# A change to a kernel

A Trainium2 kernel in raw Bass. Each change is traced through the code before it is run; then its result is given, and at the end why.

## The inputs

From the reference program:

~~~python
D_MODEL = 1024
BATCH = 1
SEQ = 256
DEPTH = 2
F32 = jnp.float32
GRID_W = 64
CTX_LEN = 256
N_MIXERS = 2
N_MLSTM_LAYERS = (DEPTH + 1) // 2
N_DIFF_LAYERS = DEPTH // 2
EPS = 1e-6
M_HEADS = 4
M_HEAD_DIM = D_MODEL // M_HEADS
M_CONV_W = 5
M_CHUNK = 64
M_GATES = 4 * M_HEADS
M_IN = 4 * D_MODEL + M_GATES
D_HEADS = 8
D_HEAD_DIM = D_MODEL // (2 * D_HEADS)
D_V_DIM = 2 * D_HEAD_DIM
D_IN = 3 * D_MODEL
Q_BLOCK = 128
ROPE_BASE = 10000.0
ROPE_FREQS = D_HEAD_DIM // 4
N_GROUPS = 4
EXPERTS_PER_GROUP = 8
N_EXPERTS = N_GROUPS * EXPERTS_PER_GROUP
TOP_K = 2
D_EXPERT = 512
MOE_BLOCK = 128
kernel_name = 'hybrid_mlstm_diffattn_hmoe'
_drawn_inputs = setup_inputs
def setup_inputs(seed: int = 0) -> dict:
    key = jax.random.key(seed)
    ks = jax.random.split(key, 32)
    nrm = lambda k, shape, s: s * jax.random.normal(k, shape, F32)
    d = D_MODEL
    f_bias = jnp.tile(jnp.linspace(3.0, 6.0, M_HEADS), 2)[None]
    return {
        'x': nrm(ks[0], (BATCH, SEQ, d), 1.0),
        'c': nrm(ks[1], (BATCH, d), 1.0),
        'ctx': nrm(ks[2], (BATCH, CTX_LEN, d), 1.0),
        'c_ctx': nrm(ks[3], (d,), 1.0),
        'ada_w': nrm(ks[4], (DEPTH, d, 6 * d), 0.5 * d ** -0.5),
        'ada_b': nrm(ks[5], (DEPTH, 6 * d), 0.02),
        'norm1_g': 1.0 + nrm(ks[6], (DEPTH, d), 0.1),
        'norm2_g': 1.0 + nrm(ks[7], (DEPTH, d), 0.1),
        'm_w_in': nrm(ks[8], (N_MLSTM_LAYERS, d, M_IN), d ** -0.5),
        'm_conv_w': nrm(ks[9], (N_MLSTM_LAYERS, M_CONV_W, 2 * d), M_CONV_W ** -0.5),
        'm_conv_b': nrm(ks[10], (N_MLSTM_LAYERS, 2 * d), 0.02),
        'm_gate_b': jnp.concatenate([nrm(ks[11], (N_MLSTM_LAYERS, 2 * M_HEADS), 0.1),
                                     f_bias + nrm(ks[12], (N_MLSTM_LAYERS, 2 * M_HEADS), 0.01)], axis=-1),
        'm_out_g': 1.0 + nrm(ks[13], (N_MLSTM_LAYERS, d), 0.1),
        'm_w_out': nrm(ks[14], (N_MLSTM_LAYERS, d, d), d ** -0.5),
        'd_w_in': nrm(ks[15], (N_DIFF_LAYERS, d, D_IN), d ** -0.5),
        'd_q_g': 1.0 + nrm(ks[16], (N_DIFF_LAYERS, D_HEAD_DIM), 0.1),
        'd_k_g': 1.0 + nrm(ks[17], (N_DIFF_LAYERS, D_HEAD_DIM), 0.1),
        'd_lq1': nrm(ks[18], (N_DIFF_LAYERS, D_HEAD_DIM), 0.1),
        'd_lk1': nrm(ks[19], (N_DIFF_LAYERS, D_HEAD_DIM), 0.1),
        'd_lq2': nrm(ks[20], (N_DIFF_LAYERS, D_HEAD_DIM), 0.1),
        'd_lk2': nrm(ks[21], (N_DIFF_LAYERS, D_HEAD_DIM), 0.1),
        'd_sub_g': 1.0 + nrm(ks[22], (N_DIFF_LAYERS, D_V_DIM), 0.1),
        'd_w_out': nrm(ks[23], (N_DIFF_LAYERS, d, d), d ** -0.5),
        'r_grp_w': nrm(ks[24], (DEPTH, d, N_GROUPS), d ** -0.5),
        'r_grp_b': nrm(ks[25], (DEPTH, N_GROUPS), 0.01),
        'r_exp_w': nrm(ks[26], (DEPTH, d, N_EXPERTS), d ** -0.5),
        'r_exp_b': nrm(ks[27], (DEPTH, N_EXPERTS), 0.01),
        'e_w_gu': nrm(ks[28], (DEPTH, N_EXPERTS, d, 2 * D_EXPERT), d ** -0.5),
        'e_w_dn': nrm(ks[29], (DEPTH, N_EXPERTS, D_EXPERT, d), D_EXPERT ** -0.5),
    }
def setup_inputs(seed=0):
    import zlib
    import numpy as np
    out = dict(_drawn_inputs(seed))
    spreads = {}
    factors = {'m_conv_b': 8.0,
     'd_q_g': 3.934,
     'd_k_g': 4.108,
     'd_lq2': 5.287,
     'd_lk2': 4.321,
     'd_sub_g': 2.981,
     'r_grp_b': 6.91,
     'r_exp_b': 5.373}
    for name, (base, spread) in spreads.items():
        noise = np.random.default_rng([zlib.crc32(name.encode()), seed]).standard_normal(out[name].shape)
        drawn = base * np.exp(spread * noise) if base else spread * noise
        out[name] = jnp.asarray(drawn.astype(out[name].dtype))
    for name, factor in factors.items():
        out[name] = (out[name] * factor).astype(out[name].dtype)
    return out
~~~

## The kernel

This version passes the check below. Parts that the changes do not touch are left out, as marked.

~~~python
import math
from contextlib import ExitStack
import concourse.bass as bass
from concourse import mybir
from concourse.alu_op_type import AluOpType as ALU
F32 = mybir.dt.float32
I32 = mybir.dt.int32
U32 = mybir.dt.uint32
ACT = mybir.ActivationFunctionType
AX_X = mybir.AxisListType.X
P = 128
D = 1024
KT = D // P
NCTX, NLAT = 256, 256
TOK = NCTX + NLAT
TILES = TOK // P
LAT = [2, 3]
ALL = [0, 1, 2, 3]
# ... lines 19 to 23 left out
DH, DDH, DDV = 8, 64, 128
LAMBDA_INIT = 0.8 - 0.6 * math.exp(-0.3)
NG, NPG = 4, 8
NE = NG * NPG
# ... lines 28 to 34 stand in the diff
W_AT = [2 * SLOT + WCH, 2 * SLOT + GU, 3 * SLOT]
X_AT = 3 * SLOT + WCH
ARENA = X_AT + TILES * D
NW = 3
STREAM = [("ada", 0, c) for c in range(4)]
# ... lines 40 to 47 left out
AT = {key: n for n, key in enumerate(STREAM)}
class Chain:
    def __init__(self, sem):
        self.sem, self.n = sem, 0
    def link(self, eng, ins):
        ins.then_inc(self.sem, 1)
        self.n += 1
        eng.wait_ge(self.sem, self.n)
def bc(ap, shape):
    return ap.to_broadcast(shape)
def hybrid_backbone(nc, x, c, ctx, c_ctx, ada_w, ada_b, norm1_g, norm2_g, m_w_in, m_conv_w,
                    m_conv_b, m_gate_b, m_out_g, m_w_out, d_w_in, d_q_g, d_k_g, d_lq1, d_lk1,
                    d_lq2, d_lk2, d_sub_g, d_w_out, r_grp_w, r_grp_b, r_exp_w, r_exp_b,
                    e_w_gu, e_w_dn, rope, out, debug=None):
    stack = ExitStack()
    sb = lambda name, shape, dt=F32: stack.enter_context(nc.sbuf_tensor(name, shape, dt))
    own = []
    def sem(name):
        if not own:
            return stack.enter_context(nc.semaphore(name))
        own[-1].append(nc.alloc_semaphore(name=name))
        return own[-1][-1]
# ... lines 70 to 76 left out
    arena = sb("arena", [P, ARENA])
    bank = [stack.enter_context(nc.psum_tensor(f"bank{i}", [P, HALF], F32)) for i in range(8)]
# ... lines 79 to 86 left out
    gu_w = [region(s * SLOT, KT, D) for s in range(3)]
    dn_w = [region(s * SLOT + GU, DE // P, D) for s in range(3)]
# ... lines 89 to 91 left out
    h2T = region(W_AT[2], KT, TOK)
    S1 = sb("S1", [P, 2, D])
    S2 = sb("S2", [P, 2, D + 16])
    MASK = sb("MASK", [P, 3, HALF])
    ident = sb("ident", [P, P])
    upto = sb("upto", [P, P])
    after = sb("after", [P, P])
    before = sb("before", [P, P])
    ones = sb("ones", [P, P])
    veca, vecb, vecc = (region(i * P, P) for i in range(3))
    rowv = region(3 * P, HALF)[0:1, :]
    vT = sb("vT", [P, 3, P])
    modT = sb("modT", [P, 2, 6 * KT, 2])
    rw = sb("rw", [P, KT, 64])
    rowb = sb("rowb", [P, HALF])
    sc = sb("sc", [P, KT, 32])
    small = sb("small", [P, 640])
# ... lines 109 to 120 stand in the diff
    N1G, N2G, CONVB, CONVW = 0, 16, 32, 48
# ... lines 122 to 129 stand in the diff
        kind, *at = STREAM[n]
        src = ada_w[at[0]] if kind == "ada" else WSRC[kind]
        src = src[:, at[-1] * HALF:(at[-1] + 1) * HALF].rearrange("(k p) n -> p k n", p=P)
        if n >= NW:
            eng.wait_ge(w_used, n - NW + 1)
        eng.dma_start(wch[n % NW], src).then_inc(w_loaded[n % NW], 16)
    def chunk(eng, n):
        eng.wait_ge(w_loaded[n % NW], 16 * (n // NW + 1))
        return wch[n % NW]
    def load_rw(eng, layer):
        with nc.allow_non_contiguous_dma(reason="narrow router weights"):
            eng.dma_start(rw[:, :, 0:NG], r_grp_w[layer].rearrange("(k p) n -> p k n", p=P)).then_inc(rw_loaded, 16)
            eng.dma_start(rw[:, :, NG:NG + NE], r_exp_w[layer].rearrange("(k p) n -> p k n", p=P)).then_inc(rw_loaded, 16)
    ada_mm, ada_cp, ada_tr, ada_out = sem("ada_mm"), sem("ada_cp"), sem("ada_tr"), sem("ada_out")
    adas = small[:, 384:640].rearrange("p (b n) -> p b n", b=2)
    ADA = [n for n, key in enumerate(STREAM) if key[0] == "ada"]
    def ada_multiply(pe, n):
# ... lines 147 to 150 left out
        for k in range(KT):
            for q in range(4):
                last = pe.matmul(bank[6][32 * q:32 * q + 32, 0:P], sc[:, k, :],
                                 w[:, k, q * P:(q + 1) * P], start=(k == 0), stop=(k == KT - 1),
                                 skip_group_check=True)
        last.then_inc(ada_mm, 1)
    def ada_turn(pe, n):
# ... lines 158 to 161 left out
        pe.transpose(bank[7][:, 0:P], adas[:, i % 2, :],
                     ident[:]).then_inc(ada_tr, 1)
# ... lines 164 to 170 left out
    def ada_finish(dve, n):
        i = ADA.index(n)
        _, layer, ci = STREAM[n]
        dve.wait_ge(ada_tr, i + 1)
        turned = bank[7][:, 0:P].rearrange("p (q s) -> p q s", q=4)
        bias = vT[:, 0, layer * 48 + ci * 4:layer * 48 + ci * 4 + 4].unsqueeze(2)
        dve.tensor_tensor(modT[:, layer, ci * 4:ci * 4 + 4, :], turned[:, :, 0:2], bc(bias, [P, 4, 2]),
                          ALU.add).then_inc(ada_out, 1)
    @phase
# ... lines 180 to 186 stand in the diff
                sp.dma_start(vecc[0:8, :], m_out_g[0].rearrange("(r p) -> r p", p=P)).then_inc(vec, 16)
                sp.dma_start(vecc[8:16, :], c[0].rearrange("(r p) -> r p", p=P)).then_inc(vec, 16)
                sp.dma_start(vecc[16:24, :], c_ctx.rearrange("(r p) -> r p", p=P)).then_inc(vec, 16)
                sp.dma_start(vecc[24:25, :], d_sub_g).then_inc(vec, 16)
                sp.dma_start(veca[0:96, :], ada_b.rearrange("l (r p) -> (l r) p", p=P)).then_inc(vec, 16)
                for n in range(7):
                    load_chunk(sp, n)
            @block.scalar
            def _(act):
# ... lines 196 to 199 left out
                parts = [(GATE_B, m_gate_b)]
                for layer in range(2):
                    parts += [(GRP + 36 * layer, r_grp_b[layer:layer + 1, :]), (GRP + 36 * layer + NG, r_exp_b[layer:layer + 1, :])]
                parts += [(QG, d_q_g), (KG, d_k_g), (LQ, d_lq1), (LQ + DDH, d_lk1), (LQ + 2 * DDH, d_lq2), (LQ + 3 * DDH, d_lk2)]
                for at, src in parts:
# ... lines 205 to 223 stand in the diff
                sel(ident[:], ones[:], ALU.is_equal, 1, -1, 0.0).then_inc(const, 1)
                sel(upto[:], ones[:], ALU.is_ge, -1, 1, 0.0).then_inc(const, 1)
                sel(after[:], ones[:], ALU.is_ge, 1, -1, 0.0).then_inc(const, 1)
                sel(before[:], ones[:], ALU.is_gt, -1, 1, 0.0).then_inc(const, 1)
# ... lines 228 to 231 left out
                pool.iota(iot[:, 0:NE], pattern=[[-1, NE]], base=NE, channel_multiplier=0).then_inc(const, 1)
                pool.iota(iot[:, NE:NE + NBMAX], pattern=[[B, NBMAX]], base=B, channel_multiplier=0).then_inc(const, 1)
            @block.vector
            def _(dve):
                dve.memset(eps[:], EPS).then_inc(scr, 1)
                dve.memset(sc[:], 0.0).then_inc(scr, 1)
                dve.memset(rw[:], 0.0).then_inc(scr, 1)
                dve.wait_ge(const, 12)
                dve.tensor_copy(iof[:, 0:NE + NBMAX], iot[:, 0:NE + NBMAX]).then_inc(scr, 1)
                dve.wait_ge(scr, 4)
                dve.wait_ge(vt_t, 3)
                dve.tensor_copy(vT[:, 0, 0:96], bank[0][:, 0:96]).then_inc(vt_r, 1)
                dve.tensor_copy(vT[:, 1, :], bank[0][:, 128:256]).then_inc(vt_r, 1)
                dve.tensor_copy(vT[:, 2, 0:25], bank[0][:, 256:281]).then_inc(vt_r, 1)
                dve.wait_ge(vt_t, 4)
                dve.tensor_copy(rowb[:, 0:NROW], bank[1][:, 0:NROW]).then_inc(rb, 1)
                for n in range(4):
                    ada_copy(dve, n)
                    ada_finish(dve, n)
            @block.tensor
            def _(pe):
                pe.wait_ge(const, 3)
                pe.wait_ge(vec, 16 * 9)
                pe.transpose(bank[0][:, 0:96], veca[0:96, :], ident[0:96, 0:96]).then_inc(vt_t, 1)
                pe.transpose(bank[0][:, 128:256], vecb[:], ident[:]).then_inc(vt_t, 1)
                pe.transpose(bank[0][:, 256:281], vecc[0:25, :], ident[0:25, 0:25]).then_inc(vt_t, 1)
                pe.wait_ge(rowl, 16 * 11)
                pe.matmul(bank[1][:, 0:NROW], ones[0:1, :], rowv[0:1, 0:NROW], start=True, stop=True).then_inc(vt_t, 1)
                pe.wait_ge(scr, 6)
                for n in range(4):
                    ada_multiply(pe, n)
                    ada_turn(pe, n)
                    pe.sem_inc(w_used, 1)
    @phase
    def norm(layer, which, tiles, dst, extra_sync=None):
# ... lines 267 to 272 left out
        sq, st, rs, a_, xn, tr, ev = (sem(f"norm{layer}{which}_{n}") for n in (
            "squares", "std", "rstd", "scale", "rows", "turned", "out"))
        with nc.Block() as block:
            @block.sync
            def _(sp):
                if extra_sync:
                    extra_sync(sp)
            @block.scalar
            def _(act):
                for i, t in enumerate(tiles):
                    if i:
                        act.wait_ge(sq, i)
                    act.activation(S2[:, 0, 0:D], X[:, t, :], ACT.Square, accum_out=ss[:, i:i + 1]).then_inc(sq, 1)
                act.wait_ge(sq, nt)
                act.activation(std[:, 0:nt], ss[:, 0:nt], ACT.Sqrt, bias=eps[:], scale=1.0 / D).then_inc(st, 1)
                act.wait_ge(a_, 1)
                for si in range(nt // 2):
                    s = tiles[2 * si] // 2
                    for k in (2, 3, 6, 7):
                        act.wait_ge(tr, KT * si + 2 * (k // 2) + 2)
                        act.activation(dst[:, k, 256 * s:256 * s + 256], bank[4 * si + k // 2][:, 256 * (k % 2):256 * (k % 2) + 256], ACT.Identity,
                                       bias=shift[:, k, s:s + 1], scale=A[:, k, s:s + 1]).then_inc(ev, 1)
            @block.vector
            def _(dve):
                dve.scalar_tensor_tensor(out=A, in0=scale, scalar=1.0, in1=bc(g, [P, KT, 2]), op0=ALU.add,
                                         op1=ALU.mult).then_inc(a_, 1)
# ... lines 299 to 301 left out
                dve.wait_ge(a_, 1)
                for si in range(nt // 2):
                    s = tiles[2 * si] // 2
                    if si:
                        dve.wait_ge(tr, KT * si)
                    for j in range(2):
                        i = 2 * si + j
                        dve.tensor_scalar(S1[:, j, :], X[:, tiles[i], :], rstd[:, i:i + 1], None, ALU.mult).then_inc(xn, 1)
                    for k in (0, 1, 4, 5):
                        dve.wait_ge(tr, KT * si + 2 * (k // 2) + 2)
                        dve.tensor_scalar(dst[:, k, 256 * s:256 * s + 256], bank[4 * si + k // 2][:, 256 * (k % 2):256 * (k % 2) + 256],
                                          A[:, k, s:s + 1], shift[:, k, s:s + 1], ALU.mult, ALU.add).then_inc(ev, 1)
            @block.tensor
            def _(pe):
                for si in range(nt // 2):
                    pe.wait_ge(xn, 2 * si + 2)
                    for k in range(KT):
                        for j in range(2):
                            last = pe.transpose(bank[4 * si + k // 2][:, (k % 2) * 256 + j * P:(k % 2) * 256 + (j + 1) * P],
                                                S1[:, j, k * P:(k + 1) * P], ident[:])
                        last.then_inc(tr, 1)
    qkT = region(SLOT, 2 * KT, TOK)
    V = region(SLOT + GU, TILES, D)
    O = region(GU, TILES, D)
# ... lines 326 to 328 left out
    def mlstm_project():
# ... lines 330 to 336 left out
        gmm, gdv, gac, fmm, done = (sem(f"gates_{n}") for n in ("mm", "vector", "scalar", "sums", "done"))
        unit, ev, padz, cv, si_, chain = (sem(f"mproj_{n}") for n in ("unit", "evacuated", "pads", "conv", "silu", "chain"))
        wg = sem("mproj_gate_w")
# ... lines 340 to 349 left out
        with nc.Block() as block:
            @block.sync
            def _(sp):
                with nc.allow_non_contiguous_dma(reason="narrow gate weights"):
                    sp.dma_start(rw[:, :, 0:16], m_w_in[0][:, 4 * D:4 * D + 16].rearrange("(k p) n -> p k n", p=P)).then_inc(wg, 16)
# ... lines 355 to 361 stand in the diff
                for t in ALL:
                    for k in range(KT):
                        last = pe.matmul(bank[3][:, 64 * t:64 * t + 64], hT[:, k, t * P:(t + 1) * P], rw[:, k, :],
                                         start=(k == 0), stop=(k == KT - 1))
# ... lines 366 to 385 left out
                for what, n in plan:
                    if what == "unit":
# ... lines 388 to 390 left out
                        if n == 1:
# ... lines 392 to 395 left out
                            pe.matmul(bank[4][:, 64:96], ones[:], flat, start=True, stop=True).then_inc(fmm, 1)
# ... lines 397 to 407 left out
            def _(act):
# ... lines 409 to 416 left out
                for u in range(NU):
# ... lines 418 to 429 left out
                    else:
                        j, z = u // 4 - 6, u % 4
                        act.activation(O[:, z, j * HALF:(j + 1) * HALF], bank[u % 3][:], ACT.Sigmoid).then_inc(ev, 1)
            @block.vector
            def _(dve):
# ... lines 435 to 439 left out
                dve.tensor_tensor(g16, gp[:, :, 0:16], bc(rowb[:, GATE_B:GATE_B + 16].unsqueeze(1), [P, TILES, 16]), ALU.add).then_inc(gdv, 1)
                dve.wait_ge(gdv, 1)
                f = g16[:, :, 8:16]
                dve.scalar_tensor_tensor(out=af, in0=f, scalar=-1.0, in1=f, op0=ALU.mult, op1=ALU.max).then_inc(gdv, 1)
# ... lines 444 to 460 left out
                def conv(m):
# ... lines 462 to 469 left out
                    dve.scalar_tensor_tensor(out=ac, in0=pd[:, :, 4:260], scalar=col(4), in1=ac, op0=ALU.mult, op1=ALU.add).then_inc(cv, 1)
# ... lines 471 to 491 left out
    def mlstm_attend():
# ... lines 493 to 503 left out
        gd = [small[:, a:a + 8] for a in (144, 152)]
        den = [small[:, a:a + 8] for a in (160, 168)]
        rr = [small[:, a:a + 8] for a in (176, 184)]
        ssq, std, rstd = small[:, 192:208], small[:, 208:224], small[:, 224:240]
        PT = [S1[:, b, 0:HALF] for b in range(2)]
        junk = [S1[:, b, HALF:HALF + 256] for b in range(2)]
# ... lines 510 to 516 stand in the diff
                    if h:
                        pe.wait_ge(aD, h)
                    for d in range(2):
                        for t in ALL:
                            last = pe.matmul(bank[d][:, t * P:(t + 1) * P], bc(ag[:, t, 4 * d + h:4 * d + h + 1], [P, P]),
                                             ident[:], start=True, stop=True)
# ... lines 523 to 564 left out
            def _(dve):
                ch = Chain(chain)
                def masked(h):
# ... lines 568 to 577 left out
                    dve.tensor_scalar(nM[h % 2], M[h % 2], -1.0, None, ALU.mult).then_inc(aM, 1)
# ... lines 579 to 581 left out
                def products(h):
# ... lines 583 to 597 left out
                    for t in ALL:
# ... lines 599 to 604 left out
                        dve.scalar_tensor_tensor(out=into, in0=part, scalar=r[:, 2 * t + o:2 * t + o + 1], in1=into,
                                                 op0=ALU.mult, op1=ALU.add).then_inc(pr, 1)
# ... lines 607 to 667 left out
    def output(layer, tiles, src, colv, wkey, prefetch):
# ... lines 669 to 674 left out
        with nc.Block() as block:
            @block.sync
            def _(sp):
                load_rw(sp, layer)
                prefetch(sp)
            @block.tensor
            def _(pe):
# ... lines 682 to 688 left out
                pe.wait_ge(ev, KT)
# ... lines 690 to 699 left out
            def _(act):
                gate_rows(None, act, layer, 2, streams, gm, ge)
                if layer:
                    act.wait_ge(cl, 1)
                for k in range(1, KT, 2):
                    act.wait_ge(tr, k + 1)
                    act.activation(rT[:, k, :], bank[(4 + k) % 8][:, 0:nt * P], ACT.Copy, scale=colv(k)).then_inc(ev, 1)
            @block.vector
            def _(dve):
                if layer:
                    dve.tensor_scalar(small[:, 28:29], vT[:, 2, SUBG:SUBG + 1], 1.0 - LAMBDA_INIT, None, ALU.mult).then_inc(cl, 1)
                    dve.wait_ge(cl, 1)
                for k in range(0, KT, 2):
                    dve.wait_ge(tr, k + 1)
                    dve.tensor_scalar(rT[:, k, :], bank[(4 + k) % 8][:, 0:nt * P], colv(k), None, ALU.mult).then_inc(ev, 1)
                dve.wait_ge(ge, 2 * len(streams))
                for j, t in enumerate(tiles):
                    for cc in range(2):
# ... lines 718 to 721 left out
                        dve.tensor_tensor(tmp[u % 2], bank[u % 8][:], G[:, t // 2, cc * HALF:(cc + 1) * HALF], ALU.mult).then_inc(yt, 1)
# ... lines 723 to 726 left out
    def route(layer, tiles):
# ... lines 728 to 739 left out
        ncol, nb, base = take(1), take(1), take(NE)
        key32 = iof[:, 0:NE]
        lgm, dv, ac, cn, pm, hb, nbd, tbm, tbd, pd, rt, re, chain = (sem(f"route{layer}_{n}") for n in (
            "logits", "vector", "scalar", "counts", "prefix", "rows_free", "blocks", "table_mm", "table", "pos",
            "row_turned", "row_ready", "chain"))
        sca = [sem(f"route{layer}_scattered{b}") for b in range(2)]
        with nc.Block() as block:
            @block.tensor
            def _(pe):
# ... lines 749 to 754 left out
                for j, t in enumerate(tiles):
                    for hf in range(2):
# ... lines 757 to 759 left out
                        for k in range(4):
                            last = pe.transpose(bank[4 + u % 4][:, k * P:(k + 1) * P], h2T[:, 4 * hf + k, t * P:(t + 1) * P], ident[:])
# ... lines 762 to 764 left out
                pe.matmul(bank[1][:, 0:nt * NE], before[:], flat, start=True, stop=True)
                pe.matmul(bank[1][:, 128:128 + nt * NE], ones[:], flat, start=True, stop=True)
                for j in range(nt):
# ... lines 768 to 776 stand in the diff
                act.activation(gx, gx, ACT.Exp).then_inc(ac, 1)
                for u in range(2 * nt):
                    act.wait_ge(rt, u + 1)
                    if u >= 4 and u % 2 == 0:
                        act.wait_ge(sca[(u // 2) % 2], 32 * (u // 4))
                    act.activation(S1[:, (u // 2) % 2, (u % 2) * HALF:(u % 2 + 1) * HALF], bank[4 + u % 4][:], ACT.Copy).then_inc(re, 1)
                    if u == 3 or (nt == 2 and u == 3):
                        act.wait_ge(dv, 2)
                        act.activation(e2, e2, ACT.Exp).then_inc(ac, 1)
            @block.vector
            def _(dve):
# ... lines 788 to 822 left out
                dve.tensor_copy(ncol[0:NE, :], bank[2][0:NE, 0:1]).then_inc(nbd, 1)
                dve.wait_ge(nbd, 1)
                dve.tensor_scalar(tmp[0:NE, 0, 0:NBMAX - 1], iof[0:NE, NE:NE + NBMAX - 1], ncol[0:NE, :], 1.0,
                                  ALU.is_lt, ALU.add, accum_out=nb[0:NE, :]).then_inc(nbd, 1)
                L(dve.tensor_copy(rk.rearrange("p t n -> p (t n)"), bank[1][:, 0:nt * NE]))
                L(dve.tensor_copy(tot.rearrange("p t n -> p (t n)"), bank[1][:, 128:128 + nt * NE]))
                for j in range(1, nt):
                    L(dve.tensor_tensor(rk[:, j, :], rk[:, j, :], tot[:, j - 1, :], ALU.add))
# ... lines 831 to 838 stand in the diff
                    L(dve.tensor_reduce(t2, tmp, AX_X, ALU.add))
                    dve.tensor_copy(pos[:, o, 0:nt], t2).then_inc(pd, 1)
                    dve.wait_ge(pd, o + 1)
            @block.gpsimd
            def _(pool):
                pool.wait_ge(pd, 2)
                for j in range(nt):
                    pool.wait_ge(re, 2 * j + 2)
                    for o in range(2):
                        pool.indirect_dma_start(
                            out=xs, out_offset=bass.IndirectOffsetOnAxis(ap=pos[:, o, j:j + 1].bitcast(U32), axis=0),
                            in_=S1[:, j % 2, :], in_offset=None).then_inc(sca[j % 2], 16)
# ... lines 851 to 863 stand in the diff
        xr = region(a0, 256)
        xT = region(a0 + 256, 256)
        sg, av, aT = (region(a0 + 512 + i * P, P) for i in range(3))
        yb = region(a0 + 1024, 256)
# ... lines 868 to 966 stand in the diff
        nt = len(tiles)
        streams = [0, 1] if nt == 4 else [1]
        Y = region(SLOT, 2 * nt, D)
        gm, ge, chain, xo, st = (sem(f"comb{layer}_{n}") for n in ("gate_mm", "gate", "chain", "added", "stored"))
        yl = [sem(f"comb{layer}_rows{j}") for j in range(nt)]
        with nc.Block() as block:
            @block.gpsimd
            def _(pool):
# ... lines 975 to 981 stand in the diff
                gate_rows(pe, None, layer, 5, streams, gm, ge)
            @block.scalar
            def _(act):
                gate_rows(None, act, layer, 5, streams, gm, ge)
            @block.vector
            def _(dve):
                ch = Chain(chain)
                dve.wait_ge(ge, 2 * len(streams))
                for j, t in enumerate(tiles):
                    dve.wait_ge(yl[j], 32)
                    a, b = Y[:, 2 * j, :], Y[:, 2 * j + 1, :]
                    ch.link(dve, dve.tensor_scalar(a, a, gat[:, 0, j:j + 1], None, ALU.mult))
                    ch.link(dve, dve.scalar_tensor_tensor(out=a, in0=b, scalar=gat[:, 1, j:j + 1], in1=a, op0=ALU.mult, op1=ALU.add))
                    ch.link(dve, dve.tensor_tensor(a, a, G[:, t // 2, :], ALU.mult))
                    dve.tensor_tensor(X[:, t, :], X[:, t, :], a, ALU.add).then_inc(xo, 1)
            @block.sync
            def _(sp):
                if extra_sync:
                    extra_sync(sp)
                if layer:
                    for j, t in enumerate(tiles):
                        sp.wait_ge(xo, j + 1)
                        sp.dma_start(out[0, (t - 2) * P:(t - 1) * P, :], X[:, t, :]).then_inc(st, 16)
                    sp.wait_ge(st, 16 * nt)
# ... lines 1006 to 1010 left out
    def diff_project():
# ... lines 1012 to 1018 left out
        unit, ev, rp, sqs, st, xo, tr, te, chain = (sem(f"dproj_{n}") for n in (
            "unit", "evacuated", "rope", "squares", "std", "rows", "turned", "columns", "chain"))
        units = []
        for cidx in (2, 3, 0, 1, 4, 5):
            kind = "qkv"[cidx // 2]
# ... lines 1024 to 1041 left out
        with nc.Block() as block:
            @block.sync
            def _(sp):
                sp.dma_start(cs, rope).then_inc(rp, 16)
                for n in range(AT[("d_in", 2)] + NW, AT[("d_out", 1)] + 1):
                    load_chunk(sp, n)
            @block.tensor
            def _(pe):
# ... lines 1050 to 1057 left out
                for what, n in plan:
                    if what == "unit":
                        cidx, kind, hf, t = units[n]
# ... lines 1061 to 1082 left out
            def _(act):
                def columns(n):
                    cidx, kind, hf, t = units[n]
                    act.wait_ge(tr, n + 1)
                    src = bank[5][:].rearrange("p (h n) -> p h n", h=4)
                    dst = kT[:, 4 * hf:4 * hf + 4, t * P:(t + 1) * P] if kind == "k" else qT[:, 4 * hf:4 * hf + 4, (t - 2) * P:(t - 1) * P]
                    act.activation(dst, src, ACT.Copy).then_inc(te, 1)
# ... lines 1090 to 1104 left out
            def _(dve):
# ... lines 1106 to 1117 left out
                def rows(n):
                    cidx, kind, hf, t = units[n]
# ... lines 1120 to 1147 left out
    def diff_attend():
# ... lines 1149 to 1157 left out
        with nc.Block() as block:
# ... lines 1159 to 1214 left out
            def _(dve):
                ch = Chain(chain)
                L = lambda ins: ch.link(dve, ins)
                for o in range(2):
                    a = LQ + 2 * DDH * o
                    dve.tensor_tensor_reduce(small[:, 320:384], rowb[:, a:a + DDH], rowb[:, a + DDH:a + 2 * DDH], 1.0, 0.0,
                                             ALU.mult, ALU.add, lamb[:, o:o + 1]).then_inc(lam_s, 1)
                    dve.wait_ge(lam_s, o + 1)
                def maxima(i):
# ... lines 1224 to 1226 left out
                    dve.tensor_scalar(stat[:, i, 0:2], stat[:, i, 4:6], -scale, None, ALU.mult).then_inc(mx, 2)
# ... lines 1228 to 1235 left out
                for i in range(16):
# ... lines 1237 to 1243 left out
                    dve.scalar_tensor_tensor(out=e1, in0=e1, scalar=stat[:, i, 7:8], in1=e0, op0=ALU.mult, op1=ALU.add).then_inc(pr, 1)
# ... lines 1245 to 1248 left out
                for j in range(2):
                    sq = S1[:, 0, :]
                    L(dve.tensor_tensor(sq, A1[:, j, :], A1[:, j, :], ALU.mult))
                    L(dve.tensor_reduce(ss[:, 8 * j:8 * j + 8], sq.rearrange("p (h n) -> p h n", h=8), AX_X, ALU.add))
                dve.tensor_copy(small[:, 104:105], eps[:]).then_inc(fin, 1)
                dve.wait_ge(fin, 2)
                L(dve.reciprocal(rstd, std))
# ... lines 1256 to 1295 stand in the diff
    stack.close()
_INS = ["x", "c", "ctx", "c_ctx", "ada_w", "ada_b", "norm1_g", "norm2_g", "m_w_in", "m_conv_w", "m_conv_b", "m_gate_b",
        "m_out_g", "m_w_out", "d_w_in", "d_q_g", "d_k_g", "d_lq1", "d_lk1", "d_lq2", "d_lk2", "d_sub_g", "d_w_out",
        "r_grp_w", "r_grp_b", "r_exp_w", "r_exp_b", "e_w_gu", "e_w_dn"]
_OUT = (1, NLAT, D)
# ... lines 1301 to 1328 left out
~~~

## The check

Each version is built for the chip and then run in the instruction-level simulator with its race detector on. The run must end, and the outputs must be finite and agree with the reference within bounds. A version can fail by a data race, a semaphore race, a deadlock, NaN or inf, wrong values, a read of memory that it has not written, or a refusal by the build. The simulator fills memory that was never written with NaN and refuses most reads of bytes that still belong to an earlier tile.

## Change 1, to the kernel above

~~~diff
--- before.py
+++ after.py
@@ -28,7 +28,8 @@
 DE = 512
 B = 32
 NBMAX = TOK // B
-XROWS = 3 * TOK
+TMAX = NE + 2 * TOK // B
+XROWS = (TMAX + 1) * B
 GU, DN = 8192, 4096
 SLOT = GU + DN
 WCH = 4096
@@ -109,12 +110,12 @@
     eps = sb("eps", [P, 1])
     iot = sb("iot", [P, 96], I32)
     iof = sb("iof", [P, 96])
-    tab = sb("tab", [1, 96], I32)
+    tab = sb("tab", [1, 2 * NE + 1], I32)
     pos = sb("pos", [P, 2, TILES], I32)
     gat = sb("gat", [P, 2, TILES])
     xs = nc.dram_tensor("xs", (XROWS, D), F32, kind="Internal").ap()
     ys = nc.dram_tensor("ys", (XROWS, D), F32, kind="Internal").ap()
-    tabd = nc.dram_tensor("tabd", (2, 96), I32, kind="Internal").ap()
+    tabd = nc.dram_tensor("tabd", (2, 2 * NE + 1), I32, kind="Internal").ap()
     G = S2[:, :, 0:D]
     GATE_B, GRP, QG, KG, LQ = 0, 16, 88, 152, 216
     NROW = LQ + 4 * DDH
@@ -122,8 +123,8 @@
     OUTG, CVEC, CCTX, SUBG = 0, 8, 16, 24
     w_loaded = [sem(f"w_loaded{s}") for s in range(NW)]
     w_used = sem("w_used")
-    gu_loaded = [sem(f"gu_loaded{s}") for s in range(3)]
-    dn_loaded = [sem(f"dn_loaded{s}") for s in range(3)]
+    gu_loaded = [[sem(f"gu_loaded{s}_{b}") for b in range(2)] for s in range(3)]
+    dn_loaded = [[sem(f"dn_loaded{s}_{b}") for b in range(2)] for s in range(3)]
     rw_loaded = sem("rw_loaded")
     WSRC = {"m_in": m_w_in[0], "m_out": m_w_out[0], "d_in": d_w_in[0], "d_out": d_w_out[0]}
     def load_chunk(eng, n):
@@ -180,7 +181,6 @@
     def setup():
         vec, rowl, xl, const, vt_t, vt_r, rb, scr = (sem(f"setup_{n}") for n in (
             "vec", "row", "x", "const", "turned", "columns", "rows", "silu"))
-        zero, zrow = sem("setup_zero"), sem("setup_zrow")
         with nc.Block() as block:
             @block.sync
             def _(sp):
@@ -205,19 +205,15 @@
                     act.dma_start(rowv[0:1, at:at + src.shape[1]], src).then_inc(rowl, 16)
                 act.dma_start(X[:, 0:2, :], ctx[0].rearrange("(t p) d -> p t d", p=P)).then_inc(xl, 16)
                 act.dma_start(X[:, 2:4, :], x[0].rearrange("(t p) d -> p t d", p=P)).then_inc(xl, 16)
-                act.wait_ge(zero, 1)
-                act.dma_start(xs[2 * TOK:2 * TOK + B, :], S1[0:B, 0, :]).then_inc(zrow, 16)
                 act.wait_ge(vt_r, 3)
                 act.activation(sc[:, :, 0], vT[:, 2, CCTX:CCTX + KT], ACT.Silu).then_inc(scr, 1)
                 act.activation(sc[:, :, 1], vT[:, 2, CVEC:CVEC + KT], ACT.Silu).then_inc(scr, 1)
                 act.wait_ge(rowl, 16 * len(parts))
                 act.wait_ge(xl, 32)
-                act.wait_ge(zrow, 16)
             @block.gpsimd
             def _(pool):
                 pool.memset(ones[:], 1.0).then_inc(const, 1)
                 pool.memset(MASK[:], 0.0).then_inc(const, 1)
-                pool.memset(S1[0:B, 0, :], 0.0).then_inc(zero, 1)
                 pool.wait_ge(const, 2)
                 sel = lambda o, i, op, cm, st, fill: pool.affine_select(
                     out=o, in_=i, compare_op=op, fill=fill, base=0, pattern=[[st, P]], channel_multiplier=cm)
@@ -355,7 +351,7 @@
                 for n in range(7, AT[("m_out", 1)] + 1):
                     load_chunk(sp, n)
                     if n == 12:
-                        sp.dma_start(gu_w[0], e_w_gu[0, 0].rearrange("(k p) n -> p k n", p=P)).then_inc(gu_loaded[0], 16)
+                        load_expert(sp, 0, 0, 0, 0, "g")
             @block.tensor
             def _(pe):
                 pe.wait_ge(wg, 16)
@@ -510,7 +506,19 @@
         ab, aD, aM, ex, gu_, s_mm, td, pr, tr, pt, pv, ro, sq, fin, chain = (sem(f"matt_{n}") for n in (
             "rows", "masked", "negmax", "exp", "guard", "scores", "products", "weights", "turned", "copied",
             "heads", "gated", "squares", "final", "chain"))
+        zero, filled = sem("matt_zero"), sem("matt_filled")
         with nc.Block() as block:
+            @block.gpsimd
+            def _(pool):
+                pool.memset(G[:, 0, :], 0.0).then_inc(zero, 1)
+            @block.sync
+            def _(sp):
+                sp.wait_ge(zero, 1)
+                for dram in (xs, ys):
+                    sp.dma_start(dram[0:TMAX * B, :].rearrange("(n p) d -> p n d", p=P),
+                                 bc(G[:, 0:1, :], [P, TMAX * B // P, D])).then_inc(filled, 16)
+                sp.dma_start(xs[TMAX * B:XROWS, :], G[0:B, 0, :]).then_inc(filled, 16)
+                sp.wait_ge(filled, 48)
             @block.tensor
             def _(pe):
                 def rows(h):
@@ -768,9 +776,9 @@
                     last = pe.matmul(bank[2][0:NE, 0:P], cnt[:, j, :], ones[:], start=(j == 0), stop=(j == nt - 1))
                 last.then_inc(pm, 1)
                 pe.wait_ge(nbd, 2)
-                pe.matmul(bank[3][:, 0:NE], bc(ncol[0:NE, :], [NE, P]), before[0:NE, 0:NE], start=True, stop=True)
-                pe.matmul(bank[3][:, NE:2 * NE], bc(nb[0:NE, :], [NE, P]), ident[0:NE, 0:NE], start=True, stop=True)
-                pe.matmul(bank[3][:, 2 * NE:3 * NE], bc(nb[0:NE, :], [NE, P]), before[0:NE, 0:NE], start=True, stop=True).then_inc(tbm, 1)
+                pe.matmul(bank[3][:, 0:NE], bc(nb[0:NE, :], [NE, P]), ident[0:NE, 0:NE], start=True, stop=True)
+                pe.matmul(bank[3][:, NE:2 * NE], bc(nb[0:NE, :], [NE, P]), before[0:NE, 0:NE], start=True, stop=True)
+                pe.matmul(bank[3][:, 2 * NE:2 * NE + 1], bc(nb[0:NE, :], [NE, P]), ones[0:NE, 0:1], start=True, stop=True).then_inc(tbm, 1)
             @block.scalar
             def _(act):
                 act.wait_ge(dv, 1)
@@ -831,8 +839,8 @@
                     if j + 1 < nt:
                         L(dve.tensor_tensor(tot[:, j, :], tot[:, j, :], tot[:, j - 1, :], ALU.add))
                 dve.wait_ge(tbm, 1)
-                dve.tensor_copy(tab[0:1, :], bank[3][0:1, 0:96]).then_inc(tbd, 1)
-                L(dve.tensor_copy(base, bank[3][:, 0:NE]))
+                dve.tensor_copy(tab[0:1, :], bank[3][0:1, 0:2 * NE + 1]).then_inc(tbd, 1)
+                L(dve.tensor_scalar(base, bank[3][:, NE:2 * NE], float(B), None, ALU.mult))
                 L(dve.tensor_tensor(rk, rk, bc(base.unsqueeze(1), [P, nt, NE]), ALU.add))
                 for o, oh in enumerate((oh1, oh2)):
                     L(dve.tensor_tensor(tmp, rk, oh, ALU.mult))
@@ -851,13 +859,21 @@
                 for b in range(2):
                     pool.wait_ge(sca[b], 16 * nt)
     N_OF = [len(range(s, NE, 3)) for s in range(3)]
-    def load_expert(eng, layer, e, s, parts="gd"):
+    def load_expert(eng, layer, e, s, i, parts="gd"):
         gsrc = e_w_gu[layer].rearrange("e (k p) n -> p e k n", p=P)
         dsrc = e_w_dn[layer].rearrange("e (k p) n -> p e k n", p=P)
         if "g" in parts:
-            eng.dma_start(gu_w[s].unsqueeze(1), gsrc[:, bass.ds(e, 1), :, :]).then_inc(gu_loaded[s], 16)
+            for piece in range(4):
+                if piece >= 2:
+                    eng.wait_ge(gu_loaded[s][piece % 2], 32 * i + 16)
+                ks = slice(2 * piece, 2 * piece + 2)
+                eng.dma_start(gu_w[s][:, ks, :].unsqueeze(1), gsrc[:, bass.ds(e, 1), ks, :]).then_inc(gu_loaded[s][piece % 2], 16)
         if "d" in parts:
-            eng.dma_start(dn_w[s].unsqueeze(1), dsrc[:, bass.ds(e, 1), :, :]).then_inc(dn_loaded[s], 16)
+            for piece in range(2):
+                if "g" in parts:
+                    eng.wait_ge(gu_loaded[s][piece], 32 * (i + 1))
+                ks = slice(2 * piece, 2 * piece + 2)
+                eng.dma_start(dn_w[s][:, ks, :].unsqueeze(1), dsrc[:, bass.ds(e, 1), ks, :]).then_inc(dn_loaded[s][piece], 16)
     @phase
     def experts(layer, prefetch):
         a0 = W_AT[2]
@@ -868,99 +884,109 @@
         xl, xt_t, xt_c, gu_mm, si_, a_, at_t, at_c, dn_mm, yc, yst = (sem(f"moe{layer}_{n}") for n in (
             "rows", "rows_turned", "columns", "gate_up", "silu", "hidden", "hidden_turned", "hidden_columns",
             "down", "copied", "stored"))
-        row = lambda n, e: tab[0:1, bass.ds(e + n * NE, 1)]
-        quarters = lambda dram, r0: dram[bass.ds(r0, B), :].rearrange("t (c n) -> c t n", c=4)
-        def over_experts(eng, body):
-            with eng.Fori(0, NE // 3) as i:
-                for s in range(3):
-                    body(i * 3 + s, s, i)
-            for s in range(NE % 3):
-                body(NE // 3 * 3 + s, s, NE // 3)
-        def blocks(eng, e, body, rows=False):
-            nb = eng.value_load(row(1, e), min_val=1, max_val=NBMAX)
-            t0 = eng.value_load(row(2, e), min_val=0, max_val=NE + 2 * NBMAX)
-            r0 = eng.value_load(row(0, e), min_val=0, max_val=2 * TOK) if rows else None
-            with eng.Fori(0, nb) as j:
-                body(t0 + j, (r0 + j * B) if rows else None)
+        quarters = lambda dram, t: dram[bass.ds(t * B, B), :].rearrange("t (c n) -> c t n", c=4)
+        before_layer = [layer * n for n in N_OF]
+        def blocks_of(eng, e):
+            return (eng.value_load(tab[0:1, bass.ds(e, 1)], min_val=1, max_val=NBMAX),
+                    eng.value_load(tab[0:1, bass.ds(e + NE, 1)], min_val=0, max_val=TMAX - 1))
+        def total(eng):
+            return eng.value_load(tab[0:1, 2 * NE:2 * NE + 1], min_val=NE, max_val=TMAX)
         with nc.Block() as block:
             @block.sync
             def _(sp):
                 def refill(e, s, i):
-                    nb = sp.value_load(row(1, e - 3), min_val=1, max_val=NBMAX)
-                    t0 = sp.value_load(row(2, e - 3), min_val=0, max_val=NE + 2 * NBMAX)
+                    nb, t0 = blocks_of(sp, e - 3)
                     sp.wait_ge(gu_mm, t0 + nb)
-                    load_expert(sp, layer, e, s, "g")
+                    load_expert(sp, layer, e, s, i + before_layer[s], "g")
+                    for piece in range(2):
+                        sp.wait_ge(gu_loaded[s][piece], (i + before_layer[s] + 1) * 32)
                     sp.wait_ge(dn_mm, t0 + nb)
-                    load_expert(sp, layer, e, s, "d")
+                    load_expert(sp, layer, e, s, i + before_layer[s], "d")
                 with sp.Fori(1, NE // 3) as i:
                     for s in range(3):
                         refill(i * 3 + s, s, i)
                 for s in range(NE % 3):
                     refill(NE // 3 * 3 + s, s, NE // 3)
-                prefetch(sp, gu_mm, dn_mm, row)
+                prefetch(sp, dn_mm, blocks_of)
             @block.gpsimd
             def _(pool):
-                def load(t, r0):
-                    pool.wait_ge(xt_c, t + 1)
-                    pool.dma_start(xr, quarters(xs, r0)).then_inc(xl, 16)
-                over_experts(pool, lambda e, s, i: blocks(pool, e, load, rows=True))
+                def load(t):
+                    pool.dma_start(xr, quarters(xs, t)).then_inc(xl, 16)
+                n = total(pool)
+                load(0)
+                with pool.Fori(1, n + 1) as t:
+                    pool.wait_ge(xt_t, t)
+                    load(t)
+                pool.wait_ge(xl, (n + 1) * 16)
+                pool.memset(xr[:, 0:1], 0.0)
             @block.tensor
             def _(pe):
+                def turn_rows(t):
+                    pe.wait_ge(xl, (t + 1) * 16)
+                    for hf in range(2):
+                        last = pe.transpose(bank[0][:, hf * P:(hf + 1) * P], xr[:, hf * P:(hf + 1) * P], ident[:])
+                    last.then_inc(xt_t, 1)
+                def one_block(t, s, i):
+                    pe.wait_ge(xt_c, t + 1)
+                    for b in range(2):
+                        pe.wait_ge(gu_loaded[s][b], (i + 1) * 32)
+                    for k in range(KT):
+                        w = gu_w[s][:, k, :].rearrange("p (h n) -> p h n", h=2)
+                        lhs = xT[:, (k % 2) * P + (k // 2) * B:(k % 2) * P + (k // 2) * B + B]
+                        for q in range(4):
+                            last = pe.matmul(bank[1][32 * q:32 * q + 32, 0:256], lhs, w[:, :, q * P:(q + 1) * P],
+                                             start=(k == 0), stop=(k == KT - 1), skip_group_check=True)
+                    last.then_inc(gu_mm, 1)
+                    turn_rows(t + 1)
+                    pe.wait_ge(a_, t + 1)
+                    pe.transpose(bank[2][:, 0:P], av, ident[:]).then_inc(at_t, 1)
+                    pe.wait_ge(at_c, t + 1)
+                    for b in range(2):
+                        pe.wait_ge(dn_loaded[s][b], (i + 1) * 16)
+                    pe.wait_ge(yc, t + 1)
+                    for f in range(DE // P):
+                        for q in range(4):
+                            last = pe.matmul(bank[3][32 * q:32 * q + 32, 0:256], aT[:, f * B:(f + 1) * B],
+                                             dn_w[s][:, f, q * 256:(q + 1) * 256], start=(f == 0), stop=(f == DE // P - 1),
+                                             skip_group_check=True)
+                    last.then_inc(dn_mm, 1)
                 def expert(e, s, i):
-                    def body(t, _):
-                        pe.wait_ge(xl, (t + 1) * 16)
-                        for hf in range(2):
-                            last = pe.transpose(bank[0][:, hf * P:(hf + 1) * P], xr[:, hf * P:(hf + 1) * P], ident[:])
-                        last.then_inc(xt_t, 1)
-                        pe.wait_ge(xt_c, t + 2)
-                        pe.wait_ge(gu_loaded[s], (i + 1 + layer * N_OF[s]) * 16)
-                        for k in range(KT):
-                            w = gu_w[s][:, k, :].rearrange("p (h n) -> p h n", h=2)
-                            lhs = xT[:, (k % 2) * P + (k // 2) * B:(k % 2) * P + (k // 2) * B + B]
-                            for q in range(4):
-                                last = pe.matmul(bank[1][32 * q:32 * q + 32, 0:256], lhs, w[:, :, q * P:(q + 1) * P],
-                                                 start=(k == 0), stop=(k == KT - 1), skip_group_check=True)
-                        last.then_inc(gu_mm, 1)
-                        pe.wait_ge(a_, t + 1)
-                        pe.transpose(bank[2][:, 0:P], av, ident[:]).then_inc(at_t, 1)
-                        pe.wait_ge(at_c, t + 1)
-                        pe.wait_ge(dn_loaded[s], (i + 1 + layer * N_OF[s]) * 16)
-                        pe.wait_ge(yc, t + 1)
-                        for f in range(DE // P):
-                            for q in range(4):
-                                last = pe.matmul(bank[3][32 * q:32 * q + 32, 0:256], aT[:, f * B:(f + 1) * B],
-                                                 dn_w[s][:, f, q * 256:(q + 1) * 256], start=(f == 0), stop=(f == DE // P - 1),
-                                                 skip_group_check=True)
-                        last.then_inc(dn_mm, 1)
-                    blocks(pe, e, body)
-                over_experts(pe, expert)
+                    nb, t0 = blocks_of(pe, e)
+                    with pe.Fori(0, nb) as j:
+                        one_block(t0 + j, s, i + before_layer[s])
+                turn_rows(0)
+                with pe.Fori(0, NE // 3) as i:
+                    for s in range(3):
+                        expert(i * 3 + s, s, i)
+                for s in range(NE % 3):
+                    expert(NE // 3 * 3 + s, s, NE // 3)
             @block.vector
             def _(dve):
-                dve.memset(xT, 0.0).then_inc(xt_c, 1)
-                def body(t, _):
+                def columns(t):
                     dve.wait_ge(xt_t, t + 1)
                     dve.tensor_copy(xT, bank[0][:, 0:256]).then_inc(xt_c, 1)
+                n = total(dve)
+                columns(0)
+                with dve.Fori(0, n) as t:
                     dve.wait_ge(si_, t + 1)
                     dve.tensor_tensor(av, sg, bank[1][:, P:2 * P], ALU.mult).then_inc(a_, 1)
+                    columns(t + 1)
                     dve.wait_ge(at_t, t + 1)
                     dve.tensor_copy(aT, bank[2][:, 0:P]).then_inc(at_c, 1)
-                over_experts(dve, lambda e, s, i: blocks(dve, e, body))
             @block.scalar
             def _(act):
                 act.activation(yb[:, 0:1], eps[:], ACT.Copy).then_inc(yc, 1)
                 act.dma_start(tabd[layer:layer + 1, :], tab[0:1, :]).then_inc(yst, 16)
-                def body(t, r0):
+                n = total(act)
+                with act.Fori(0, n) as t:
                     act.wait_ge(gu_mm, t + 1)
                     act.activation(sg, bank[1][:, 0:P], ACT.Silu).then_inc(si_, 1)
                     act.wait_ge(dn_mm, t + 1)
                     act.wait_ge(yst, (t + 1) * 16)
                     act.activation(yb, bank[3][:, 0:256], ACT.Copy).then_inc(yc, 1)
                     act.wait_ge(yc, t + 2)
-                    act.dma_start(quarters(ys, r0), yb).then_inc(yst, 16)
-                over_experts(act, lambda e, s, i: blocks(act, e, body, rows=True))
-                nb = act.value_load(row(1, NE - 1), min_val=1, max_val=NBMAX)
-                t0 = act.value_load(row(2, NE - 1), min_val=0, max_val=NE + 2 * NBMAX)
-                act.wait_ge(yst, (t0 + nb + 1) * 16)
+                    act.dma_start(quarters(ys, t), yb).then_inc(yst, 16)
+                act.wait_ge(yst, (n + 1) * 16)
                 act.activation(sg[:, 0:1], eps[:], ACT.Copy).then_inc(yc, 1)
     @phase
     def combine(layer, tiles, extra_sync=None):
@@ -975,7 +1001,7 @@
                 for j in range(nt):
                     for o in range(2):
                         pool.indirect_dma_start(
-                            out=Y[:, 2 * j + o, :], out_offset=None, in_=ys[0:2 * TOK, :],
+                            out=Y[:, 2 * j + o, :], out_offset=None, in_=ys[0:TMAX * B, :],
                             in_offset=bass.IndirectOffsetOnAxis(ap=pos[:, o, j:j + 1].bitcast(U32), axis=0)).then_inc(yl[j], 16)
             @block.tensor
             def _(pe):
@@ -1256,40 +1282,35 @@
                 for j in range(2):
                     v = A1[:, j, :].rearrange("p (h n) -> p h n", h=8)
                     L(dve.tensor_tensor(v, v, bc(rstd[:, 8 * j:8 * j + 8].unsqueeze(2), [P, 8, DDV]), ALU.mult))
-    def prefetch0(sp):
-        load_expert(sp, 0, 1, 1)
-    def after_out0(sp):
-        load_expert(sp, 0, 0, 0, "d")
-    def prefetch1(sp):
-        load_expert(sp, 1, 1, 1) if False else None
+    def under_output0(sp):
+        load_expert(sp, 0, 1, 1, 0)
+    def under_norm0(sp):
+        load_expert(sp, 0, 0, 0, 0, "d")
+        load_expert(sp, 0, 2, 2, 0)
+    def next_layer(sp, dn_mm, blocks_of):
+        nb, t0 = blocks_of(sp, NE - 2)
+        sp.wait_ge(dn_mm, t0 + nb)
+        load_expert(sp, 1, 0, 0, N_OF[0])
+    def first_chunks(sp):
+        for n in range(AT[("d_in", 2)], AT[("d_in", 2)] + NW):
+            load_chunk(sp, n)
+    def under_norm1(sp):
+        load_expert(sp, 1, 1, 1, N_OF[1])
+        load_expert(sp, 1, 2, 2, N_OF[2])
     setup()
     norm(0, 0, ALL, hT)
     mlstm_project()
     mlstm_attend()
-    output(0, ALL, O, lambda k: vT[:, 2, OUTG + k:OUTG + k + 1], "m_out", prefetch0)
-    def rest0(sp):
-        load_expert(sp, 0, 0, 0, "d")
-        load_expert(sp, 0, 2, 2)
-    norm(0, 1, ALL, h2T, rest0)
+    output(0, ALL, O, lambda k: vT[:, 2, OUTG + k:OUTG + k + 1], "m_out", under_output0)
+    norm(0, 1, ALL, h2T, under_norm0)
     route(0, ALL)
-    def next_layer(sp, gu_mm, dn_mm, row):
-        nb = sp.value_load(row(1, NE - 2), min_val=1, max_val=NBMAX)
-        t0 = sp.value_load(row(2, NE - 2), min_val=0, max_val=NE + 2 * NBMAX)
-        sp.wait_ge(dn_mm, t0 + nb)
-        load_expert(sp, 1, 0, 0)
     experts(0, next_layer)
-    def first_chunks(sp):
-        for n in range(AT[("d_in", 2)], AT[("d_in", 2)] + NW):
-            load_chunk(sp, n)
     combine(0, ALL, first_chunks)
     norm(1, 0, ALL, hT)
     diff_project()
     diff_attend()
     output(1, LAT, A1, lambda k: small[:, 28:29], "d_out", lambda sp: None)
-    def rest1(sp):
-        load_expert(sp, 1, 1, 1)
-        load_expert(sp, 1, 2, 2)
-    norm(1, 1, LAT, h2T, rest1)
+    norm(1, 1, LAT, h2T, under_norm1)
     route(1, LAT)
     experts(1, lambda *a: None)
     combine(1, LAT)
~~~

### Trace

1. Hunks in order.
 - Constants: `TMAX = NE + 2 * TOK // B` = 32 + 32 = 64, `XROWS` = 65·32 = 2080.
 - Buffers: `tab` becomes [1, 65], `tabd` (2, 65), `xs` and `ys` 2080 rows.
 - Semaphores: `gu_loaded` and `dn_loaded` become 3×2.
 - setup: the S1 memset and the 32-row zero DMA go.
 - mlstm_project: the early expert load becomes a `load_expert` call.
 - mlstm_attend: a Pool memset of `G[:, 0, :]` and three fill DMAs appear.
 - route: bank 3 columns become nb, block prefix, total; `base` is scaled by 32.
 - `load_expert`: DMAs are split in pieces.
 - experts: flat loops over t, one-block lookahead, and a Pool tail.
 - combine: gather bound 2048. Tail: helpers renamed, load indices passed.

2. Table and row space. `before` is 1 where column > partition, so `bc(nb)` times it gives the exclusive block prefix; `ones[0:NE, 0:1]` gives the total. Three start=True matmuls share bank 3, but the Trainium skill (PSUM) says the first-matmul flag clears bits, not data, so earlier columns survive. `tab` copies 65 columns: nb at e, prefix at e+32, total at 64. With nb = max(1, ceil(count/32)) and 1024 assignments, the sum is at most 64. `base` = 32·prefix keeps pos below 2048. Lookahead block n ≤ 64 reads rows up to 2080 = XROWS. Closed.

3. Who writes those rows? `dram[0:TMAX * B, :]` is 2048 rows, 16 groups of 128, sourced from a broadcast of `G[:, 0:1, :]`; the third DMA fills `xs[2048:2080]`. The memset increments `zero` and SP waits on it. `filled` reaches 3·16 = 48 and is waited for only at the full count. Padding rows and the extra block are thus finite, in both layers. Whether attend uses S2 for something else lies in left-out lines; the printed lines show only S1 pieces and `small`. No finding there.

4. Removed setup lines: `zero` and `zrow` had their own semaphores, so `dve.wait_ge(const, 12)` keeps its count. Closed.

5. Does the piecewise load mix increments? For load i, pieces 0 and 1 go to semaphores 0 and 1; pieces 2 and 3 wait for 32i+16, so each semaphore has one DMA in flight. Load 0: 16, then 32. Load 11: wait 368, finish 384. The down pieces add one 16 per load per semaphore, and PE waits `(i + 1) * 16`. N_OF = [11, 11, 10]: expert 30 is slot 0, i = 10; expert 31 is slot 1, i = 10; expert 29 is slot 2, i = 9. Layer 1 starts at 11, 11, 10, which are the passed arguments. Before piece 0 of load i, the previous load's full count has been waited for, by the `"d" in parts` branch or by `refill`. Early expert 0 loads "g" alone; its next load is the refill at i = 1, whose gu_mm wait needs PE to have seen 32 on both. Closed.

6. Weight refill against readers. `refill` for e = 3 waits gu_mm ≥ t0+nb of expert 0, then dn_mm ≥ the same, both per-layer and cumulative over blocks. Last: expert 31 waits on expert 28, the previous user of slot 1. `next_layer` waits for expert 30's dn_mm before refilling slot 0. Closed.

7. PE and Vector pipeline.
 - bank 0: PE writes block t+1 after `pe.wait_ge(xt_c, t + 1)`, so block t has been copied out.
 - xT: `columns(t + 1)` waits xt_t ≥ t+2, which follows gate/up of t; the skill (TensorE) says matmuls complete in program order.
 - bank 1 and sg at t+1: PE waited a_ ≥ t+1 in block t, after si_ and Vector's read.
 - bank 2 and aT: at_c ≥ t+1 and the in-order down matmuls cover them.
 - bank 3: yc ≥ t+1 means block t−1 was copied.
 - yb: yst ≥ (t+1)·16 starts at 16 from the tabd DMA, one DMA in flight at a time.
 No cycle: turn_rows(t+1) needs load t+1, which needs xt_t ≥ t+1, already given. Closed.

8. Pool loop with n = 40. load(0) makes xl 16 and PE turns block 0, so xt_t = 1. Trip t = 1 waits xt_t ≥ 1 and loads block 1. Middle trip 20 waits xt_t ≥ 20, so block 19 has been read. Last trip 40 waits xt_t ≥ 40 and loads block 40, making xl 41·16 = 656. Each overwrite by DMA is covered.

9. Pool tail: `pool.wait_ge(xl, (n + 1) * 16)` then `pool.memset(xr[:, 0:1], 0.0)`. Is the last read of xr finished by then? PE's block t = 39 calls `turn_rows(t + 1)`, that is turn_rows(40): `pe.wait_ge(xl, (t + 1) * 16)` with t = 40 is 656, then the transpose reads `xr[:, 0:P]`, which includes column 0. Both engines are released by the same value 656. PE's completion would show as xt_t = 41, but Pool's last xt_t wait was for 40. So a Pool write of xr column 0 and a PE read of it follow one DMA with no edge between them.

10. Could something else order step 9? Pool's remaining waits are none; PE waits on no Pool increment except xl, which the DMA raises. The block end comes after both. PE reaches turn_rows(40) after gate/up of block 39, whose inputs are independent of load 40, so either may be first. The skill's overview says unsynchronised engines run in parallel and such access is a hazard. This happens in both layers for every n. The value is harmless, since block n is never multiplied, but the detector looks at accesses.

11. Combine gathers `ys[0:2048]`, all filled or written; Act waits for (n+1)·16 first. The `under_*` helpers keep the places of the old prefetches. Closed.

12. Weighing: the arithmetic, counts and lookahead hold. The one open access is the final memset of `xr[:, 0:1]` against PE's last lookahead transpose, unordered on every schedule and met first at the end of experts(0). Hidden S2 use in attend is only a possibility and would be a race too. The forecast is a data race.

Verdict before the run: it fails with a data race (chance of passing: 12 in 100).

### Result

The version failed with a data race.

~~~text
RaceCondition: Single-core race (core 0)
WRITE(arena) without proper synchronization with prior op READ(arena) which is PE instruction #3613, but this WRITE is only synchronized with PE instructions through #3563.
Prior Instruction I-3953 :  PE Matmult wait:S[moe0_rows]>=R[PE_tmp_3950] out=[dt.float32@bank0_set:[[512, 128], [1, 128]]] in=[dt.float32@ident_set:[[128, 128], [1, 128]], dt.float32@arena_set+36864:[[45056, 128], [1, 128]]] start_tensor_calc=True stop_tensor_calc=True is_transpose=True tile_size=(128, 128) tile_position=(0, 0) 
Current Instruction I-3447 :  PL Memset wait:S[moe0_rows]>=R[Pool_tmp_3444] out=[dt.float32@arena_set+36864:[[45056, 128], [1, 1]]] mode=Const constant=0 
~~~

## Trying a fix

Step 9 found it: Pool's Memset I-3447 and PE's transpose I-3953 both wait only on `moe0_rows` (`xl`), and both touch arena+36864, column 0 of `xr`. PE #3613 lies beyond #3563. The tail needs PE's completion count `xt_t` at n + 1.

~~~diff
--- before.py
+++ after.py
@@ -919,4 +919,5 @@
                     load(t)
                 pool.wait_ge(xl, (n + 1) * 16)
+                pool.wait_ge(xt_t, n + 1)
                 pool.memset(xr[:, 0:1], 0.0)
             @block.tensor
~~~

`turn_rows(0)` and the n calls of `turn_rows(t + 1)` raise `xt_t` to exactly n + 1, each after its second transpose, so the memset follows every PE read of `xr`. PE needs nothing from Pool after load n, so the wait cannot deadlock. The main risk is a fault hidden until now: the run stopped in experts(0), so the expert loads of layer 1 and the phases after it have not been shown to hold. Chance of passing: 86 in 100.

The patched version passed the check.

The run confirms that Pool's memset, held for `xt_t` at n + 1, no longer races, and that no hidden fault shows in the simulator; the patched version was not run on a chip. The patch cures the fault and keeps the whole change. It gives up only the overlap of that memset with the last transpose. The `xl` wait above it is now implied, since `turn_rows` makes it before `xt_t` rises.

## Why change 1 failed

The deciding rule is in the Trainium skill's architecture page: engines run in parallel and only semaphores order them. Two engines released by one DMA's count have no order between them. Before the change Pool's last access to `xr` was the last block's load, held behind `xt_c`; there was no lookahead load and no write after it.

On a chip (not run) the same overlap is possible, but the skipped order would do no harm: the read block n is turned into `xT` and never multiplied, and the memset writes a finite 0.0. The objection is the checker's.

The trace in hindsight. The trace's forecast of a data race was right, for the real cause. Step 9 decided it; step 10 found no other edge. The result settles that race and, through the patched version, the finite-fill, table, load-count and lookahead doubts of steps 2 to 8 as far as the simulator goes. Step 3's doubt over S2 in attend rested on left-out lines; the patched version keeps the fill of `G[:, 0, :]`, so no fault showed there.

To carry over. When a lookahead loop ends with an extra load, check whether a write added after it waits for the consumer's read of that last buffer, and not merely for the DMA completion that also releases the consumer.
